# A change to a kernel

A Trainium2 kernel in Tile. Each change is traced through the code before it is run; then its result is given, and at the end why.

## The inputs

From the reference program:

~~~python
D_MODEL = 1024
BATCH = 1
SEQ = 512
DEPTH = 1
DEC_BATCH = 8
DEC_SEQ = 4
PAST_LEN = 4096
PAGE_SIZE = 128
PLE_DIM = 256
D_FF = 2816
EPS = 1e-6
SSD_HEADS = 16
SSD_HEADDIM = 64
SSD_DINNER = SSD_HEADS * SSD_HEADDIM
SSD_STATE = 128
SSD_GROUPS = 2
CONV_W = 4
SSD_CHUNK = 128
CONV_DIM = SSD_DINNER + 2 * SSD_GROUPS * SSD_STATE
HG_HEADS = 8
HG_DK = 128
HG_DV = 128
HG_WIDTH = HG_HEADS * HG_DV
HG_CHUNK = 16
D_MIX = SSD_DINNER + HG_WIDTH
D_IN_PROJ = SSD_DINNER + CONV_DIM + SSD_HEADS + 2 * HG_HEADS * HG_DK + 2 * HG_WIDTH
kernel_name = "hymba_ssd_hgrn2_macaron_step"
_drawn_inputs = setup_inputs
def setup_inputs(seed: int = 0) -> dict:
    key = jax.random.key(seed)
    ks = iter(jax.random.split(key, 40))
    f32 = jnp.float32
    nrm = lambda shape, s: jax.random.normal(next(ks), shape, f32) * s
    gain = lambda shape: 1.0 + nrm(shape, 0.02)
    dt0 = jnp.exp(jax.random.uniform(next(ks), (DEPTH, SSD_HEADS), f32, np.log(1e-3), np.log(1e-1)))
    return {
        "x_prompt": nrm((BATCH, SEQ, D_MODEL), 1.0),
        "x_sample": nrm((DEC_BATCH, DEC_SEQ, D_MODEL), 1.0),
        "state_conv": nrm((DEPTH, DEC_BATCH, CONV_W - 1, CONV_DIM), 1.0),
        "state_ssm": nrm((DEPTH, DEC_BATCH, SSD_HEADS, SSD_HEADDIM, SSD_STATE), 0.1),
        "state_hgrn": nrm((DEPTH, DEC_BATCH, HG_HEADS, HG_DK, HG_DV), 0.3),
        "p_prompt": nrm((DEPTH, BATCH, SEQ, PLE_DIM), 1.0),
        "p_sample": nrm((DEPTH, DEC_BATCH, DEC_SEQ, PLE_DIM), 1.0),
        "norm_ffn1": gain((DEPTH, D_MODEL)),
        "w_ffn1_up": nrm((DEPTH, D_MODEL, 2 * D_FF), D_MODEL ** -0.5),
        "w_ffn1_down": nrm((DEPTH, D_FF, D_MODEL), D_FF ** -0.5),
        "norm_mix": gain((DEPTH, D_MODEL)),
        "w_in": nrm((DEPTH, D_MODEL, D_IN_PROJ), D_MODEL ** -0.5),
        "conv_w": nrm((DEPTH, CONV_W, CONV_DIM), CONV_W ** -0.5),
        "conv_b": nrm((DEPTH, CONV_DIM), 0.02),
        "dt_bias": dt0 + jnp.log(-jnp.expm1(-dt0)),
        "a_log": jnp.log(jax.random.uniform(next(ks), (DEPTH, SSD_HEADS), f32, 1.0, 16.0)),
        "d_skip": gain((DEPTH, SSD_HEADS)),
        "ssd_norm": gain((DEPTH, SSD_DINNER)),
        "hg_lb_logits": nrm((DEPTH + 1, HG_HEADS * HG_DK), 0.1),
        "hg_norm": gain((DEPTH, HG_WIDTH)),
        "w_out": nrm((DEPTH, D_MIX, D_MODEL), D_MIX ** -0.5),
        "norm_ffn2": gain((DEPTH, D_MODEL)),
        "w_ffn2_up": nrm((DEPTH, D_MODEL, 2 * D_FF), D_MODEL ** -0.5),
        "w_ffn2_down": nrm((DEPTH, D_FF, D_MODEL), D_FF ** -0.5),
        "norm_ple": gain((DEPTH, D_MODEL)),
        "w_ple_gate": nrm((DEPTH, D_MODEL, D_MODEL), D_MODEL ** -0.5),
        "w_ple_proj": nrm((DEPTH, PLE_DIM, D_MODEL), PLE_DIM ** -0.5),
        "ple_post_norm": gain((DEPTH, D_MODEL)),
        "norm_final": gain((D_MODEL,)),
    }
def setup_inputs(seed=0):
    import zlib
    import numpy as np
    out = dict(_drawn_inputs(seed))
    spreads = {}
    factors = {'norm_ffn1': 4.821,
     'd_skip': 38.844,
     'ssd_norm': 28.65,
     'hg_norm': 46.838,
     'norm_ffn2': 8.0,
     'norm_ple': 64.0,
     'ple_post_norm': 64.0,
     'norm_final': 7.473}
    for name, (base, spread) in spreads.items():
        noise = np.random.default_rng([zlib.crc32(name.encode()), seed]).standard_normal(out[name].shape)
        drawn = base * np.exp(spread * noise) if base else spread * noise
        out[name] = __import__('jax').numpy.asarray(drawn.astype(out[name].dtype))
    for name, factor in factors.items():
        out[name] = (out[name] * factor).astype(out[name].dtype)
    return out
~~~

## The kernel

This version passes the check below. Parts that the changes do not touch are left out, as marked.

~~~python
from contextlib import ExitStack
import numpy as np
import concourse.bass as bass
import concourse.tile as tile
from concourse import mybir
from concourse._compat import with_exitstack
F32 = mybir.dt.float32
F32R = mybir.dt.float32r
BF16 = mybir.dt.bfloat16
AF = mybir.ActivationFunctionType
ALU = mybir.AluOpType
PSUM = bass.MemoryType.PSUM
DRAM = bass.MemoryType.DRAM
P = 128
T = 544
TP = 512
TS_ = 32
HN = 272
NB = 8
KD = 8
NFF = 22
NH = 8
EPS = 1e-6
VEC = {}
# ... lines 25 to 30 left out
NVEC = _o
UNITS = [[(0, 0), (0, 1)], [(1, 0), (1, 1)], [(2, 0)], [(2, 1)], [(3, 0)], [(3, 1)], [(4, 0)], [(4, 1)]]
CST = {}
# ... lines 34 to 38 left out
NCST = _o
@with_exitstack
def body(ctx, tc, xT, pT, hconv, hssm, hhg, vecs, csts, w1u, w1d, w_in, w_dt, w_o, w2u, w2d, w_pg, w_pp,
         y_o, conv_o, ssmp_o, hgp_o, ssms_o, hgs_o):
    nc = tc.nc
    V, A, G, PE = nc.vector, nc.scalar, nc.gpsimd, nc.tensor
    def tt(out, a, b, op, eng=None):
        (eng or V).tensor_tensor(out=out, in0=a, in1=b, op=op)
    def stt(out, a, s, b, op0, op1):
        V.scalar_tensor_tensor(out=out, in0=a, scalar=s, in1=b, op0=op0, op1=op1)
    def ts(out, a, s1, op0, s2=None, op1=None, eng=None):
        if s2 is None:
            (eng or V).tensor_scalar(out=out, in0=a, scalar1=s1, scalar2=None, op0=op0)
        else:
            (eng or V).tensor_scalar(out=out, in0=a, scalar1=s1, scalar2=s2, op0=op0, op1=op1)
    def act(out, in_, f, scale=1.0, bias=0.0, **kw):
        A.activation(out=out, in_=in_, func=f, scale=scale, bias=bias, **kw)
    def f32(t):
        return t.bitcast(F32)
    const = ctx.enter_context(tc.tile_pool(name="const", bufs=1))
    xwp = ctx.enter_context(tc.tile_pool(name="xwp", bufs=1))
    wp = ctx.enter_context(tc.tile_pool(name="wp", bufs=3))
    dram = ctx.enter_context(tc.tile_pool(name="dram", bufs=1, space=DRAM))
    cst = const.tile([P, NCST], F32, name="cst")
    vec = const.tile([P, NVEC], F32, name="vec")
    ones = const.tile([P, P], F32, name="ones")
    epsc = const.tile([P, 1], F32, name="epsc")
    nc.sync.dma_start(vec, vecs)
    G.memset(ones, 1.0)
    G.memset(epsc, EPS)
    def vc(name, i):
        o = VEC[name][0] + i
        return vec[:, o:o + 1]
    def vs(name, a=0, b=None):
        o, w = VEC[name]
        return vec[:, o + a:o + (w if b is None else b)]
    def cs(name):
        o, w = CST[name]
        return cst[:, o:o + w]
    big = ctx.enter_context(tc.tile_pool(name="big", bufs=2, space=PSUM))
    sm = ctx.enter_context(tc.tile_pool(name="sm", bufs=4, space=PSUM))
    def small():
        return sm.tile([P, 512], F32, name="ps_s", tag="s")
    def slab(src, n=KD):
        raw = wp.tile([P, 8, P], F32, name="wraw", tag="wraw", bufs=2)
        hi = wp.tile([P, 8, P], F32R, name="whi", tag="whi")
        lo = wp.tile([P, 8, P], F32R, name="wlo", tag="wlo")
        nc.sync.dma_start(raw[:, :n], src)
        A.copy(hi[:, :n], raw[:, :n])
        tt(lo[:, :n], raw[:, :n], f32(hi[:, :n]), ALU.subtract)
        return hi, lo
    def rep4(pool, a, n=P):
        t = pool.tile([P, 4, TS_], F32, name="rp4", tag="rp4", bufs=1)
        A.copy(t[:n], a.unsqueeze(1).to_broadcast([n, 4, TS_]))
        return t[:n].rearrange("p a b -> p (a b)")
    def diag8(a):
        return bass.AP(tensor=a.tensor, offset=a.offset, ap=[a.ap[0], [40, 4], [1, 8]])
    BORD = (0, 2, 4, 6, 1, 3, 5, 7)
    def mm6(ps, whi, wlo, xhi, xlo, start, stop, m=P):
        seq = ((whi, xhi), (whi, xlo), (wlo, xhi))
        for n, (w, x) in enumerate(seq):
            for hf in range(2):
                PE.matmul(ps[:m, hf, :HN], w, x[:, hf * HN:(hf + 1) * HN], start=start and n == 0,
                          stop=stop and n == 2)
    def h2(t):
        return t.rearrange("p (a b) -> p a b", a=2)
    def new_xw(tag):
        return xwp.tile([P, T], F32R, name=tag, tag="xw", bufs=16)
    def split(src, scale):
        hi = new_xw("xwh")
        lo = new_xw("xwl")
        act(hi, src, AF.Copy, scale=scale)
        stt(lo, src, scale, f32(hi), ALU.mult, ALU.subtract)
        return hi, lo
    def inv_rms(out, srcs, n):
        for hf in range(2):
            sl = slice(hf * HN, (hf + 1) * HN)
            ps = small()
            for i, src in enumerate(srcs):
                PE.matmul(ps[:, :HN], ones, src[:, sl], start=i == 0, stop=i == len(srcs) - 1)
            act(out[:, sl], ps[:, :HN], AF.Sqrt, scale=1.0 / n, bias=epsc)
        V.reciprocal(out, out)
    def rms_split(xs, nname):
        return [split(xs[k], vc(nname, k)) for k in range(KD)]
    def rms_sq(xs, sqp, pool_adds=6):
        acc = None
        for k in range(KD):
            sq = sqp.tile([P, T], F32, name="sq", tag="sq" if k else "sqa", bufs=2 if k else 1)
            act(sq, xs[k], AF.Square)
            if acc is None:
                acc = sq
            else:
                tt(acc, acc, sq, ALU.add, eng=G if k < pool_adds else V)
        return acc
    def rms_r(acc):
        r = xwp.tile([P, T], F32, name="r", tag="r", bufs=2)
        inv_rms(r, [acc], 1024)
        return r
    def ffn(xs, nname, wu, wd, fp, pre, pool_adds=6):
# ... lines 138 to 141 left out
        for j in range(NFF):
            pss = []
            for q in range(2):
                hi, lo = pre.pop(0) if pre else slab(wu[2 * j + q])
                ps = big.tile([P, 2, 512], F32, name="ps_up", tag="big")
# ... lines 147 to 152 left out
                t = fp.tile([P, T], F32, name="ft", tag="ft", bufs=4)
# ... lines 154 to 158 left out
            hh = fp.tile([P, T], F32R, name="hh", tag="h", bufs=44)
            hl = fp.tile([P, T], F32R, name="hl", tag="h", bufs=44)
            A.copy(hh, pss[1])
            tt(hl, pss[1], f32(hh), ALU.subtract)
            hs.append((hh, hl))
        for m in range(KD):
            ps = big.tile([P, 2, 512], F32, name="ps_dn", tag="big")
            for s0 in range(0, NFF, 8):
                n = min(8, NFF - s0)
                hi, lo = slab(wd[m, :, s0:s0 + n], n)
                for k in range(n):
                    kk = s0 + k
                    mm6(ps, hi[:, k], lo[:, k], hs[kk][0], hs[kk][1], kk == 0, kk == NFF - 1)
            stt(h2(xs[m]), ps[:, :, :HN], 0.5, h2(xs[m]), ALU.mult, ALU.add)
    x_sp = dram.tile([KD, P, T], F32, name="x_sp")
    acs_d = dram.tile([5, 16, P], F32, name="acs_d")
    with tc.tile_pool(name="f1", bufs=1, reuse_waits="tile") as fp:
        xs, pre = [], []
        for k in range(KD):
            t = fp.tile([P, T], F32, name=f"x{k}")
            nc.sync.dma_start(t, xT[k])
            xs.append(t)
            if k == 0:
                pre.append(slab(w1u[0]))
        pre.append(slab(w1u[1]))
        nc.sync.dma_start(cst, csts)
        ffn(xs, "n_f1", w1u, w1d, fp, pre, 0)
        for k in range(KD):
# ... lines 187 to 190 left out
    with tc.tile_pool(name="ma", bufs=20, reuse_waits="tile") as ap:
        def ring(nm, dt=F32):
            return ap.tile([P, T], dt, name=nm, tag="a")
        def proj(src):
            hi, lo = slab(src)
            ps = big.tile([P, 2, 512], F32, name="ps_in", tag="big")
            for k in range(KD):
                mm6(ps, hi[:, k], lo[:, k], xw[k][0], xw[k][1], k == 0, k == KD - 1)
            return ps
        cT = [ring(f"cT{m}") for m in range(12)]
        with ExitStack() as mix:
            dp = mix.enter_context(tc.tile_pool(name="dtp", bufs=1, reuse_waits="tile"))
            cvs = ExitStack()
            sp = cvs.enter_context(tc.tile_pool(name="cv", bufs=1, reuse_waits="tile"))
            hist = sp.tile([P, 12, 24], F32, name="hist")
            nc.scalar.dma_start(hist, hconv)
            ncv = sp.tile([P, 12, 27], F32, name="ncv")
            SO = 3 + TP
            for m in range(12):
                ps = proj(w_in[m])
                cin = sp.tile([P, SO + 7 * NB], F32, name="cin", bufs=2)
# ... lines 212 to 220 left out
                L = SO + 7 * NB - 3
                ca = sp.tile([P, SO + 7 * NB], F32, name="ca", bufs=2)
# ... lines 223 to 229 left out
            draw = sp.tile([P, KD, 16], F32, name="draw")
            dhi = sp.tile([P, KD, 16], F32R, name="dhi")
            dlo = sp.tile([P, KD, 16], F32R, name="dlo")
# ... lines 233 to 235 left out
            ps = big.tile([P, 2, 512], F32, name="ps_dt", tag="big")
            for k in range(KD):
                mm6(ps, dhi[:, k], dlo[:, k], xw[k][0], xw[k][1], k == 0, k == KD - 1, m=16)
            dtf = sp.tile([16, T], F32, name="dtf")
# ... lines 240 to 244 left out
            dx = sp.tile([P, 80], F32, name="dx")
            tt(dx, pt[:, :80], vs("dtb"), ALU.add)
            d1 = sp.tile([P, 80], F32, name="d1")
            d2 = sp.tile([P, 80], F32, name="d2")
            dq = sp.tile([P, 80], F32, name="dq")
            dt_ = dp.tile([P, 80], F32, name="dt_")
# ... lines 251 to 257 left out
            for n in range(17, 1, -2):
                stt(dq, dq, 1.0 / n, d2, ALU.add, ALU.mult)
            stt(dq, dq, 1.0, d1, ALU.add, ALU.mult)
            ts(dq, dq, 2.0, ALU.mult)
            stt(dt_, dx, 0.0, dq, ALU.max, ALU.add)
            av = sp.tile([P, 80], F32, name="av")
            act(av, vs("alog"), AF.Exp)
            da = dp.tile([P, 80], F32, name="da")
            stt(da, av, -1.0, dt_, ALU.mult, ALU.mult)
            pa = small()
            PE.matmul(pa[:, 0:64], cs("triu"), da[:, 0:64], start=True, stop=True)
            PE.matmul(pa[:, 64:80], cs("btri")[:TS_], da[:TS_, 64:80], start=True, stop=True)
            PE.matmul(pa[:, 80:144], cs("stril"), da[:, 0:64], start=True, stop=True)
            PE.matmul(pa[:, 144:160], cs("bstril")[:TS_], da[:TS_, 64:80], start=True, stop=True)
            PE.matmul(pa[:, 160:224], ones, da[:, 0:64], start=True, stop=True)
            dam = sp.tile([TS_, NB, 16], F32, name="dam")
            tt(dam, da[:TS_, 64:80].unsqueeze(1).to_broadcast([TS_, NB, 16]),
               cs("bmask")[:TS_].unsqueeze(2).to_broadcast([TS_, NB, 16]), ALU.mult)
            PE.matmul(pa[:, 224:352], ones[:TS_], dam.rearrange("p a b -> p (a b)"), start=True, stop=True)
            acs = dp.tile([P, 80], F32, name="acs")
            V.tensor_copy(acs, pa[:, :80])
            din = dp.tile([P, 80], F32, name="din")
            act(din, pa[:, :80], AF.Exp)
            dend = dp.tile([P, 80], F32, name="dend")
            act(dend, pa[:, 80:160], AF.Exp)
            cdk = dp.tile([P, 192], F32, name="cdk")
            act(cdk, pa[:, 160:352], AF.Exp)
            pr = small()
            prs = small()
            for c in range(4):
                PE.matmul(pr[:16, c * P:(c + 1) * P], da[:, 16 * c:16 * c + 16], cs("triu"), start=True, stop=True)
            PE.matmul(prs[:16, :TS_], da[:TS_, 64:80], cs("btri")[:TS_, :TS_], start=True, stop=True)
            acr = sp.tile([16, T], F32, name="acr")
            V.tensor_copy(acr[:, :TP], pr[:16])
            V.tensor_copy(acr[:, TP:], prs[:16, :TS_])
            nc.sync.dma_start(acs_d[0:4].rearrange("c h t -> h c t"), acr[:, :TP].rearrange("p (c t) -> p c t", t=P))
            nc.sync.dma_start(acs_d[4][:, :TS_], acr[:, TP:])
            cvs.close()
            sp = mix.enter_context(tc.tile_pool(name="ssd", bufs=1, reuse_waits="tile"))
            hp = mix.enter_context(tc.tile_pool(name="hg", bufs=1, reuse_waits="tile"))
            St = [sp.tile([P, 8, 64], F32, name=f"S{g}") for g in range(2)]
            def bc3(t, o, n, w, rows=P):
                return t[:rows, o:o + n].unsqueeze(2).to_broadcast([rows, n, w])
            def ssd_chunk(c, g):
                smpl = c == 4
                n = TS_ if smpl else P
                tsl = slice(c * P, c * P + n)
                co = 16 * c + 8 * g
                Bt = cT[8 + g]
                Ct = cT[10 + g]
                tri = cs("btri")[:TS_, :TS_] if smpl else cs("triu")
                E = sp.tile([P, 8, P], F32, name="E", bufs=1)
                src = acs_d[c, 8 * g:8 * g + 8, :n]
                nc.sync.dma_start(E[:n, :, :n], src.partition_broadcast(n))
                for h in range(8):
                    ts(E[:n, h, :n], E[:n, h, :n], acs[:n, co + h:co + h + 1], ALU.subtract, 0.0, ALU.min)
                act(E[:n, :, :n], E[:n, :, :n], AF.Exp)
                pc = small()
                PE.matmul(pc[:n, :n], Bt[:, tsl], Ct[:, tsl], start=True, stop=True)
                cb = sp.tile([P, P], F32, name="cb", bufs=1)
                tt(cb[:n, :n], pc[:n, :n], tri, ALU.mult)
                tt(E[:n, :, :n], E[:n, :, :n], cb[:n, :n].unsqueeze(1).to_broadcast([n, 8, n]), ALU.mult)
                px = small()
                for q in range(4):
                    xq = cT[4 * g + q][:, tsl]
                    PE.transpose(px[:, q * P:(q + 1) * P], rep4(sp, xq) if smpl else xq, cs("ident"))
                xdt = sp.tile([P, 8, 64], F32, name="xdt", bufs=1)
                xde = sp.tile([P, 8, 64], F32, name="xde", bufs=1)
                tt(xdt, px.rearrange("p (h q) -> p h q", q=64), bc3(dt_, co, 8, 64), ALU.mult)
                tt(xde, xdt, bc3(dend, co, 8, 64), ALU.mult)
                pb = small()
                PE.transpose(pb[:, :P], rep4(sp, Bt[:, tsl]) if smpl else Bt[:, tsl], cs("ident"))
                Bk = sp.tile([P, P], F32R if smpl else F32, name="Bk", bufs=1)
                A.copy(Bk, pb[:, :P])
                yk = sp.tile([P, 8, 64], F32, name="yk", bufs=1)
                pn = small()
                for h in range(8):
                    if smpl:
                        for j in range(4):
                            PE.matmul(pn[32 * j:32 * j + 32, 64 * h:64 * h + 64], E[:n, h, :n], xdt[:n, h], start=True,
                                      stop=True, tile_position=(0, 32 * j))
                    else:
                        PE.matmul(pn[:, 64 * h:64 * h + 64], E[:, h], xdt[:, h], start=True, stop=True)
                A.copy(yk, pn.rearrange("p (h q) -> p h q", q=64))
                pi = None
                if smpl:
                    for i in (32, 96):
                        tt(Bk[i:i + 32], pb[i:i + 32, :P], f32(Bk[i:i + 32]), ALU.subtract)
                    xst = sp.tile([P, 8, 64], F32R, name="xst", bufs=1)
                    A.copy(xst, xde)
                    tt(xst[64:], xde[64:], f32(xst[64:]), ALU.subtract)
                    Cm = sp.tile([P, NB, TS_], F32, name="Cm", bufs=1)
                    tt(Cm, Ct[:, tsl].unsqueeze(1).to_broadcast([P, NB, TS_]),
                       cs("bcol").rearrange("p (a b) -> p a b", b=TS_), ALU.mult)
                    Bm = sp.tile([P, NB, P], F32R, name="Bm", tag="E", bufs=1)
                    tt(Bm, f32(Bk).unsqueeze(1).to_broadcast([P, NB, P]),
                       cs("bmask").unsqueeze(2).to_broadcast([P, NB, P]), ALU.mult)
                    pi = small()
                    h0s = {}
                    for b in BORD:
                        j = b // 2
                        h0 = sp.tile([P, 512], F32, name="h0", bufs=5)
                        nc.sync.dma_start(h0, hssm[g, b])
                        h0s[b] = h0
                        PE.matmul(pi[32 * j:32 * j + 32], Cm[:, b], h0, start=b % 2 == 0, stop=b % 2 == 1,
                                  tile_position=(0, 32 * j))
                        if b in (6, 1, 3, 5, 7):
                            for bb_ in ((0, 2, 4, 6) if b == 6 else (b,)):
                                h0 = h0s.pop(bb_)
                                pu = small()
                                PE.matmul(pu, Bm[:, bb_], xst.rearrange("p h q -> p (h q)"), start=True, stop=True)
                                h3 = h0.rearrange("p (h q) -> p h q", q=64)
                                tt(h3, h3, bc3(cdk, 64 + 16 * bb_ + 8 * g, 8, 64), ALU.mult)
                                tt(h0, h0, pu, ALU.add)
                                nc.sync.dma_start(ssms_o[g, bb_], h0)
                else:
                    pst = small()
                    PE.matmul(pst, Bk, xde.rearrange("p h q -> p (h q)"), start=True, stop=True)
                    S_ = St[g]
                    p3 = pst.rearrange("p (h q) -> p h q", q=64)
                    if c == 0:
                        V.tensor_copy(S_, p3)
                    else:
                        pi = small()
                        PE.matmul(pi, Ct[:, tsl], S_.rearrange("p h q -> p (h q)"), start=True, stop=True)
                        tt(S_, S_, bc3(cdk, co, 8, 64), ALU.mult)
                        tt(S_, S_, p3, ALU.add)
                    if c == 3:
                        nc.sync.dma_start(ssmp_o[g], S_.rearrange("p h q -> p (h q)"))
                if pi is not None:
                    tt(xdt, pi.rearrange("p (h q) -> p h q", q=64), bc3(din, co, 8, 64), ALU.mult)
                    tt(yk, yk, xdt, ALU.add)
                py = small()
                yf = yk.rearrange("p h q -> p (h q)")
                for q in range(4):
                    PE.transpose(py[:, q * P:(q + 1) * P], yf[:, q * P:(q + 1) * P], cs("ident"))
                    yq, xq = py[:, q * P:(q + 1) * P], cT[4 * g + q][:, tsl]
                    if smpl:
                        yq, xq = diag8(yq), xq.rearrange("p (j t) -> p j t", t=8)
                    stt(xq, xq, vc("d_skip", 4 * g + q), yq, ALU.mult, ALU.add)
            o_hg = []
            lb = hp.tile([P, 8], F32, name="lb")
            omlb = hp.tile([P, 8], F32, name="omlb")
            lt = hp.tile([P, 8], F32, name="lt")
# ... lines 402 to 410 left out
            smask = hp.tile([P, 2, T], BF16, name="smask")
# ... lines 412 to 416 left out
            for i in range(1):
                at = hp.tile([P, 4, P], F32, name=f"att{i}")
                G.memset(at, 0.0)
                ats.append(at)
            for h in range(NH):
                base = 20 + 4 * h
                def ev(i, nm):
                    ps = proj(w_in[base + i])
                    t = hp.tile([P, T], F32, name=nm, tag=nm, bufs=1 if nm == "v" else 2)
                    tt(h2(t), ps[:, :, :HN], h2(r), ALU.mult)
                    return t
# ... lines 428 to 430 left out
                lf = hp.tile([P, T], F32, name="lf", bufs=1)
                act(lf, f, AF.Ln)
                ts(f, f, -1.0, ALU.mult, 1.0, ALU.add)
                cw = hp.tile([P, T], F32, name="cw", bufs=2)
                bb = hp.tile([P, T], F32, name="bb", bufs=2)
                V.tensor_tensor_scan(cw, smask[:, 0], lf, 0.0, op0=ALU.mult, op1=ALU.add)
                V.tensor_tensor_scan(bb, smask[:, 1], lf, 0.0, op0=ALU.mult, op1=ALU.add)
                mid = hp.tile([P, 16], F32, name="mid", bufs=2)
                V.tensor_copy(mid, cw[:, 15:TP:32])
                bm = hp.tile([P, 4, 4], F32, name="bm", bufs=2)
                V.tensor_copy(bm.rearrange("p a b -> p (a b)"), bb[:, 15:TP:32])
                ends = hp.tile([P, 12], F32, name="ends", bufs=2)
                V.tensor_copy(ends[:, 0:4], bb[:, P - 1:TP:P])
                V.tensor_copy(ends[:, 4:12], bb[:, TP + 3::4])
                cwp = cw[:, :TP].rearrange("p (a b) -> p a b", b=32)
                tt(cwp, cwp, mid.unsqueeze(2).to_broadcast([P, 16, 32]), ALU.subtract)
                q = ev(0, "q")
                act(q, q, AF.Silu)
                e1 = hp.tile([P, T], F32, name="e1", bufs=1)
# ... lines 450 to 453 left out
                e2 = hp.tile([P, T], F32, name="e2", bufs=1)
                act(e2[:, :TP], bb[:, :TP], AF.Exp)
                tt(e2[:, :TP], e2[:, :TP], q[:, :TP], ALU.mult)
                dcs = hp.tile([P, 12], F32, name="dcs", bufs=2)
                act(dcs, ends, AF.Exp)
                b4 = bb[:, TP:].rearrange("p (a b) -> p a b", b=4)
                tt(b4, ends[:, 4:12].unsqueeze(2).to_broadcast([P, 8, 4]), b4, ALU.subtract)
                act(bb[:, TP:], bb[:, TP:], AF.Exp)
                for c in range(4):
# ... lines 463 to 465 left out
                pw = hp.tile([P, 4, 9], F32, name="pw", bufs=2)
                off = [0, 0, 2, 5]
                for i in range(1, 4):
                    tt(pw[:, :, off[i]:off[i] + i + 1], bm[:, :, i:i + 1].to_broadcast([P, 4, i + 1]),
                       bm[:, :, 0:i + 1], ALU.subtract)
                act(pw, pw, AF.Exp)
                kk4 = cw[:, :TP].rearrange("p (c j s) -> p c j s", j=4, s=32)
                kps = [None]
                for i in range(1, 4):
                    kp = hp.tile([P, 4, (i + 1) * 32], F32, name=f"kp{i}", bufs=1)
                    tt(kp.rearrange("p c (j s) -> p c j s", s=32), kk4[:, :, 0:i + 1, :],
                       pw[:, :, off[i]:off[i] + i + 1].unsqueeze(3).to_broadcast([P, 4, i + 1, 32]), ALU.mult)
                    kps.append(kp)
                pat = small()
                for c in range(4):
                    for i in range(4):
                        lt_ = kk4[:, c, 0, :] if i == 0 else kps[i][:, c]
                        PE.matmul(pat[:32 * (i + 1), c * P + 32 * i:c * P + 32 * i + 32], lt_,
                                  e1[:, c * P + 32 * i:c * P + 32 * i + 32], start=True, stop=True)
                at = ats[0]
                pat4 = pat.rearrange("p (c t) -> p c t", t=P)
                for i in range(4):
                    n = 32 * (i + 1)
                    tt(at[:n, :, 32 * i:n], pat4[:n, :, 32 * i:n],
                       cs("triu")[:n, 32 * i:n].unsqueeze(1).to_broadcast([n, 4, 32]), ALU.mult)
                v = ev(2, "v")
                vk = hp.tile([P, 4, P], F32, name="vk", bufs=1)
                kk = hp.tile([P, 4, P], F32, name="kk", bufs=1)
                pv = small()
                pk = small()
                for c in range(4):
                    PE.transpose(pv[:, c * P:(c + 1) * P], v[:, c * P:(c + 1) * P], cs("ident"))
                for c in range(4):
                    PE.transpose(pk[:, c * P:(c + 1) * P], bb[:, c * P:(c + 1) * P], cs("ident"))
                A.copy(vk.rearrange("p a b -> p (a b)"), pv)
                A.copy(kk.rearrange("p a b -> p (a b)"), pk)
                pvs = small()
                PE.transpose(pvs[:, 0:P], rep4(hp, v[:, TP:]), cs("ident"))
                PE.transpose(pvs[:, P:2 * P], rep4(hp, bb[:, TP:]), cs("ident"))
                vks = hp.tile([TS_, P], F32, name="vks", bufs=1)
                A.copy(vks, pvs[:TS_, :P])
                vst = hp.tile([P, 2, P], F32R, name="vst", bufs=1)
                A.copy(vst.rearrange("p a b -> p (a b)"), pvs[:, :2 * P])
                for i in (32, 96):
                    tt(vst[i:i + 32, 0], pvs[i:i + 32, :P], f32(vst[i:i + 32, 0]), ALU.subtract)
                tt(vst[64:, 1], pvs[64:, P:2 * P], f32(vst[64:, 1]), ALU.subtract)
                po = small()
                S = None
                for c in range(4):
                    PE.matmul(po[:, c * P:(c + 1) * P], at[:, c], vk[:, c], start=True, stop=c == 0)
                    if c:
                        PE.matmul(po[:, c * P:(c + 1) * P], e2[:, c * P:(c + 1) * P], S, start=False, stop=True)
                    psS = small()
                    PE.matmul(psS[:, :P], kk[:, c], vk[:, c], start=True, stop=True)
                    Sn = hp.tile([P, P], F32, name="S", bufs=2)
                    if S is None:
                        V.tensor_copy(Sn, psS[:, :P])
                    else:
                        stt(Sn, S, dcs[:, c:c + 1], psS[:, :P], ALU.mult, ALU.add)
                    S = Sn
                nc.sync.dma_start(hgp_o[h], S)
                ss = hp.tile([P, 8], F32, name="ss", bufs=2)
                G.memset(ss, 1.0)
                on = hp.tile([P, 5, P], F32, name="on", bufs=1)
                for c in range(4):
                    act(on[:, c], po[:, c * P:(c + 1) * P], AF.Square, accum_out=ss[:, c:c + 1])
                s0 = hp.tile([P, NB, P], F32, name="s0", bufs=1)
                nc.sync.dma_start(s0, hhg[h])
                pas = small()
                PE.matmul(pas[:TS_, :TS_], cw[:, TP:], e1[:, TP:], start=True, stop=True)
                qm = hp.tile([P, NB, TS_], F32, name="qm", bufs=1)
                tt(qm, e1[:, TP:].unsqueeze(1).to_broadcast([P, NB, TS_]),
                   cs("bcol").rearrange("p (a b) -> p a b", b=TS_), ALU.mult)
                ass = hp.tile([TS_, TS_], F32, name="ass", bufs=2)
                tt(ass, pas[:TS_, :TS_], cs("btri")[:TS_, :TS_], ALU.mult)
                pos = pas[:, P:2 * P]
                for j in range(4):
                    PE.matmul(pos[32 * j:32 * j + 32], ass, vks, start=True, stop=False, tile_position=(0, 32 * j))
                for b in BORD:
                    j = b // 2
                    PE.matmul(pos[32 * j:32 * j + 32], qm[:, b], s0[:, b], start=False, stop=b % 2 == 1,
                              tile_position=(0, 32 * j))
                act(on[:, 4], pos, AF.Square, accum_out=ss[:, 4:5])
                vb = hp.tile([P, NB, P], F32R, name="vb", bufs=1)
                tt(vb, f32(vst[:, 0]).unsqueeze(1).to_broadcast([P, NB, P]),
                   cs("bmask").unsqueeze(2).to_broadcast([P, NB, P]), ALU.mult)
                for hf in range(2):
                    pu = small()
                    PE.matmul(pu, vst[:, 1], vb[:, 4 * hf:4 * hf + 4].rearrange("p a b -> p (a b)"), start=True,
                              stop=True)
                    for i in range(4):
                        b = 4 * hf + i
                        stt(s0[:, b], s0[:, b], dcs[:, 4 + b:5 + b], pu[:, i * P:(i + 1) * P], ALU.mult, ALU.add)
                nc.sync.dma_start(hgs_o[h], s0)
                og = ev(3, "og")
                act(og, og, AF.Silu)
                act(ss[:, :5], ss[:, :5], AF.Sqrt, scale=1.0 / P, bias=epsc)
                V.reciprocal(ss[:, :5], ss[:, :5])
                tt(on[:, 0:4], po.rearrange("p (c t) -> p c t", t=P), ss[:, 0:4].unsqueeze(2).to_broadcast([P, 4, P]),
                   ALU.mult)
                ts(on[:, 4], pos, ss[:, 4:5], ALU.mult)
                poT = small()
                for c in range(4):
                    PE.transpose(poT[:, c * P:(c + 1) * P], on[:, c], cs("ident"))
                PE.transpose(pas[:, 2 * P:3 * P], on[:, 4], cs("ident"))
                oh = ring(f"oh{h}")
                stt(oh[:, :TP], poT, vc("hg_norm", h), og[:, :TP], ALU.mult, ALU.mult)
                stt(oh[:, TP:].rearrange("p (j t) -> p j t", t=8), diag8(pas[:, 2 * P:3 * P]), vc("hg_norm", h),
                    og[:, TP:].rearrange("p (j t) -> p j t", t=8), ALU.mult, ALU.mult)
                o_hg.append(oh)
                for c, g in UNITS[h]:
                    ssd_chunk(c, g)
        xp2 = ctx.enter_context(tc.tile_pool(name="x2", bufs=1, side="right", reuse_waits="tile"))
        with tc.tile_pool(name="mx", bufs=1, reuse_waits="tile") as xp:
            xs = []
            for k in range(KD):
                t = xp2.tile([P, T], F32, name=f"xb{k}")
# ... lines 583 to 585 left out
            for k in range(8):
                hi = xp.tile([P, T], F32R, name="ohh", tag="ohl", bufs=16)
                lo = xp.tile([P, T], F32R, name="ohl", tag="ohl", bufs=16)
                A.copy(hi, o_hg[k])
                tt(lo, o_hg[k], f32(hi), ALU.subtract)
                mo.append((hi, lo))
            for g in range(2):
                sqs = []
                for q in range(4):
                    m = 4 * g + q
                    ps = proj(w_in[12 + m])
                    z = xp.tile([P, T], F32, name="z", bufs=2)
                    tt(h2(z), ps[:, :, :HN], h2(r), ALU.mult)
                    act(z, z, AF.Silu)
                    tt(cT[m], cT[m], z, ALU.mult)
                    sq = xp.tile([P, T], F32, name="ysq", tag="ysq", bufs=3)
                    act(sq, cT[m], AF.Square)
                    if q:
                        tt(sqs[0], sqs[0], sq, ALU.add, eng=G if q < 3 else V)
                    else:
                        sqs.append(sq)
                rg = xp.tile([P, T], F32, name="rg", bufs=2)
                inv_rms(rg, sqs, 512)
                for q in range(4):
                    m = 4 * g + q
                    tt(cT[m], cT[m], rg, ALU.mult)
                    mo.append(split(cT[m], vc("ssd_norm", m)))
            for m in range(KD):
                xt = xs[m]
                ps = big.tile([P, 2, 512], F32, name="ps_wo", tag="big")
                for s in range(2):
                    hi, lo = slab(w_o[m, :, 8 - 8 * s:16 - 8 * s])
                    for k in range(8):
                        kk_ = 8 * s + k
                        mm6(ps, hi[:, k], lo[:, k], mo[kk_][0], mo[kk_][1], kk_ == 0, kk_ == 15)
                tt(h2(xt), ps[:, :, :HN], h2(xt), ALU.add)
    with tc.tile_pool(name="f2", bufs=1, reuse_waits="tile") as fp:
        ffn(xs, "n_f2", w2u, w2d, fp, [])
# ... lines 624 to 626 left out
        for k in range(2):
            t = fp.tile([P, T], F32, name="pt", tag="ft", bufs=4)
            nc.scalar.dma_start(t, pT[k])
            hi = fp.tile([P, T], F32R, name="pth", tag="h", bufs=44)
            lo = fp.tile([P, T], F32R, name="ptl", tag="h", bufs=44)
            A.copy(hi, t)
            tt(lo, t, f32(hi), ALU.subtract)
            ph.append((hi, lo))
        es = []
        eacc = None
        for q in range(2):
            hi, lo = slab(w_pp[q])
            for mm in range(4):
                ps = big.tile([P, 2, 512], F32, name="ps_e", tag="big")
                for k in range(2):
                    mm6(ps, hi[:, 2 * mm + k], lo[:, 2 * mm + k], ph[k][0], ph[k][1], k == 0, k == 1)
                e = fp.tile([P, T], F32, name="e", tag="h", bufs=44)
                V.tensor_copy(h2(e), ps[:, :, :HN])
                es.append(e)
                sq = fp.tile([P, T], F32, name="esq", tag="h", bufs=44)
# ... lines 647 to 651 left out
        re = fp.tile([P, T], F32, name="re", tag="h", bufs=44)
# ... lines 653 to 655 left out
        for m in range(KD):
            hi, lo = slab(w_pg[m])
            ps = big.tile([P, 2, 512], F32, name="ps_pg", tag="big")
# ... lines 659 to 661 left out
            t = fp.tile([P, T], F32, name="gt", tag="ft", bufs=4)
# ... lines 663 to 666 left out
            sq = fp.tile([P, T], F32, name="sq", tag="sq" if m else "sqa", bufs=2 if m else 1)
# ... lines 668 to 673 left out
        for m in range(KD):
            yo = fp.tile([P, T], F32, name="yo", tag="ft", bufs=4)
            stt(yo, xs[m], vc("n_fin", m), rf, ALU.mult, ALU.mult)
            nc.sync.dma_start(y_o[m], yo)
_INS = ["xT", "pT", "hconv", "hssm", "hhg", "vecs", "csts", "w1u", "w1d", "w_in", "w_dt", "w_o", "w2u",
        "w2d", "w_pg", "w_pp"]
_OUTS = [("y", (KD, P, T)), ("conv", (P, 12, 27)), ("ssmp", (2, P, 512)), ("hgp", (NH, P, P)),
         ("ssms", (2, NB, P, 512)), ("hgs", (NH, P, NB, P))]
def _shape_constants():
    s = np.arange(P)
    out = np.zeros((P, NCST), np.float32)
    def put(name, a):
        o, w = CST[name]
        out[:a.shape[0], o:o + w] = a
# ... lines 688 to 692 left out
    put("btri", np.tile(same & (q[:, None] <= q[None, :]), (1, 4)))
    put("bstril", np.tile(same & (q[:, None] > q[None, :]), (1, 4)))
# ... lines 695 to 697 left out
def _tiles(w, order=None):
    k, m = w.shape
    return w.reshape(k // P, P, m // P, P).transpose(2, 1, 0, 3)
def _layout(i):
# ... lines 702 to 709 left out
    rep = lambda v: np.broadcast_to(np.tile(np.asarray(v).reshape(16), 5)[None], (P, 80))
# ... lines 711 to 718 left out
    def up(w):
        t = _tiles(w)
        return np.stack([t[:NFF], t[NFF:]], 1).reshape(2 * NFF, P, KD, P)
# ... lines 722 to 733 left out
def kernel(**inputs):
# ... lines 735 to 740 left out
    for name in _INS:
        arr = np.ascontiguousarray(lay[name])
        arrays[f"in_{name}"] = arr
        args.append(nc.dram_tensor(f"in_{name}", arr.shape, mybir.dt.from_np(arr.dtype), kind="ExternalInput").ap())
    for name, shape in _OUTS:
        args.append(nc.dram_tensor(f"out_{name}", shape, F32, kind="ExternalOutput").ap())
# ... lines 747 to 761 left out
~~~

## The check

Each version is built for the chip and then run in the instruction-level simulator with its race detector on. The run must end, and the outputs must be finite and agree with the reference within bounds. A version can fail by a data race, a semaphore race, a deadlock, NaN or inf, wrong values, a read of memory that it has not written, or a refusal by the build. The simulator fills memory that was never written with NaN and refuses most reads of bytes that still belong to an earlier tile. Tile gives a tile its slot at its first write; tiles of one tag take their slots in the order in which the code first writes them, while other ready work may be reordered; a deadlock over slots is found when the kernel is built. The race detector takes semaphore waits and drains, with what follows from them, as order. Queue order serves between TensorE's matmuls and transposes, except in the row-tile case below; on another engine it does not order a compute instruction's write after an earlier compute instruction's read, whatever the distance. It also counts as data races, when nothing orders them, two engines on one PSUM bank and 32-partition quadrant, reads included; two matmuls from different row tiles of one tiling mode into one bank and quadrant; and two Pool instructions in which different Q7 cores both read or both write the same 16 partitions, the cores being counted from each operand's start partition. A wait on an engine's compute instruction covers its earlier compute instructions. Most reads of SBUF or PSUM bytes last written under another tensor's name are refused, padding included.

## Change 1, to the kernel above

~~~diff
--- before.py
+++ after.py
@@ -63,6 +63,8 @@
     vec = const.tile([P, NVEC], F32, name="vec")
     ones = const.tile([P, P], F32, name="ones")
     epsc = const.tile([P, 1], F32, name="epsc")
+    cdk = const.tile([P, 192], F32, name="cdk")
+    dcs8 = const.tile([P, NH, 12], F32, name="dcs8")
     nc.sync.dma_start(vec, vecs)
     G.memset(ones, 1.0)
     G.memset(epsc, EPS)
@@ -172,6 +174,9 @@
             stt(h2(xs[m]), ps[:, :, :HN], 0.5, h2(xs[m]), ALU.mult, ALU.add)
     x_sp = dram.tile([KD, P, T], F32, name="x_sp")
     acs_d = dram.tile([5, 16, P], F32, name="acs_d")
+    bk_d = dram.tile([2, P, P], F32, name="bk_d")
+    xst_d = dram.tile([2, P, 512], F32, name="xst_d")
+    vst_d = dram.tile([NH, P, 2 * P], F32, name="vst_d")
     with tc.tile_pool(name="f1", bufs=1, reuse_waits="tile") as fp:
         xs, pre = [], []
         for k in range(KD):
@@ -280,7 +285,6 @@
             act(din, pa[:, :80], AF.Exp)
             dend = dp.tile([P, 80], F32, name="dend")
             act(dend, pa[:, 80:160], AF.Exp)
-            cdk = dp.tile([P, 192], F32, name="cdk")
             act(cdk, pa[:, 160:352], AF.Exp)
             pr = small()
             prs = small()
@@ -309,14 +313,13 @@
                 E = sp.tile([P, 8, P], F32, name="E", bufs=1)
                 src = acs_d[c, 8 * g:8 * g + 8, :n]
                 nc.sync.dma_start(E[:n, :, :n], src.partition_broadcast(n))
-                for h in range(8):
-                    ts(E[:n, h, :n], E[:n, h, :n], acs[:n, co + h:co + h + 1], ALU.subtract, 0.0, ALU.min)
+                tt(E[:n, :, :n], E[:n, :, :n], acs[:n, co:co + 8].unsqueeze(2).to_broadcast([n, 8, n]), ALU.subtract)
                 act(E[:n, :, :n], E[:n, :, :n], AF.Exp)
                 pc = small()
                 PE.matmul(pc[:n, :n], Bt[:, tsl], Ct[:, tsl], start=True, stop=True)
                 cb = sp.tile([P, P], F32, name="cb", bufs=1)
                 tt(cb[:n, :n], pc[:n, :n], tri, ALU.mult)
-                tt(E[:n, :, :n], E[:n, :, :n], cb[:n, :n].unsqueeze(1).to_broadcast([n, 8, n]), ALU.mult)
+                stt(E[:n, :, :n], E[:n, :, :n], 1.0, cb[:n, :n].unsqueeze(1).to_broadcast([n, 8, n]), ALU.min, ALU.mult)
                 px = small()
                 for q in range(4):
                     xq = cT[4 * g + q][:, tsl]
@@ -327,7 +330,7 @@
                 tt(xde, xdt, bc3(dend, co, 8, 64), ALU.mult)
                 pb = small()
                 PE.transpose(pb[:, :P], rep4(sp, Bt[:, tsl]) if smpl else Bt[:, tsl], cs("ident"))
-                Bk = sp.tile([P, P], F32R if smpl else F32, name="Bk", bufs=1)
+                Bk = sp.tile([P, P], F32, name="Bk", bufs=1)
                 A.copy(Bk, pb[:, :P])
                 yk = sp.tile([P, 8, 64], F32, name="yk", bufs=1)
                 pn = small()
@@ -341,35 +344,18 @@
                 A.copy(yk, pn.rearrange("p (h q) -> p h q", q=64))
                 pi = None
                 if smpl:
-                    for i in (32, 96):
-                        tt(Bk[i:i + 32], pb[i:i + 32, :P], f32(Bk[i:i + 32]), ALU.subtract)
-                    xst = sp.tile([P, 8, 64], F32R, name="xst", bufs=1)
-                    A.copy(xst, xde)
-                    tt(xst[64:], xde[64:], f32(xst[64:]), ALU.subtract)
                     Cm = sp.tile([P, NB, TS_], F32, name="Cm", bufs=1)
                     tt(Cm, Ct[:, tsl].unsqueeze(1).to_broadcast([P, NB, TS_]),
                        cs("bcol").rearrange("p (a b) -> p a b", b=TS_), ALU.mult)
-                    Bm = sp.tile([P, NB, P], F32R, name="Bm", tag="E", bufs=1)
-                    tt(Bm, f32(Bk).unsqueeze(1).to_broadcast([P, NB, P]),
-                       cs("bmask").unsqueeze(2).to_broadcast([P, NB, P]), ALU.mult)
+                    nc.sync.dma_start(bk_d[g], Bk)
+                    nc.sync.dma_start(xst_d[g], xde.rearrange("p h q -> p (h q)"))
                     pi = small()
-                    h0s = {}
                     for b in BORD:
                         j = b // 2
-                        h0 = sp.tile([P, 512], F32, name="h0", bufs=5)
+                        h0 = sp.tile([P, 512], F32, name="h0", bufs=4)
                         nc.sync.dma_start(h0, hssm[g, b])
-                        h0s[b] = h0
                         PE.matmul(pi[32 * j:32 * j + 32], Cm[:, b], h0, start=b % 2 == 0, stop=b % 2 == 1,
                                   tile_position=(0, 32 * j))
-                        if b in (6, 1, 3, 5, 7):
-                            for bb_ in ((0, 2, 4, 6) if b == 6 else (b,)):
-                                h0 = h0s.pop(bb_)
-                                pu = small()
-                                PE.matmul(pu, Bm[:, bb_], xst.rearrange("p h q -> p (h q)"), start=True, stop=True)
-                                h3 = h0.rearrange("p (h q) -> p h q", q=64)
-                                tt(h3, h3, bc3(cdk, 64 + 16 * bb_ + 8 * g, 8, 64), ALU.mult)
-                                tt(h0, h0, pu, ALU.add)
-                                nc.sync.dma_start(ssms_o[g, bb_], h0)
                 else:
                     pst = small()
                     PE.matmul(pst, Bk, xde.rearrange("p h q -> p (h q)"), start=True, stop=True)
@@ -454,7 +440,7 @@
                 e2 = hp.tile([P, T], F32, name="e2", bufs=1)
                 act(e2[:, :TP], bb[:, :TP], AF.Exp)
                 tt(e2[:, :TP], e2[:, :TP], q[:, :TP], ALU.mult)
-                dcs = hp.tile([P, 12], F32, name="dcs", bufs=2)
+                dcs = dcs8[:, h]
                 act(dcs, ends, AF.Exp)
                 b4 = bb[:, TP:].rearrange("p (a b) -> p a b", b=4)
                 tt(b4, ends[:, 4:12].unsqueeze(2).to_broadcast([P, 8, 4]), b4, ALU.subtract)
@@ -502,13 +488,9 @@
                 pvs = small()
                 PE.transpose(pvs[:, 0:P], rep4(hp, v[:, TP:]), cs("ident"))
                 PE.transpose(pvs[:, P:2 * P], rep4(hp, bb[:, TP:]), cs("ident"))
-                vks = hp.tile([TS_, P], F32, name="vks", bufs=1)
-                A.copy(vks, pvs[:TS_, :P])
-                vst = hp.tile([P, 2, P], F32R, name="vst", bufs=1)
+                vst = hp.tile([P, 2, P], F32, name="vst", bufs=1)
                 A.copy(vst.rearrange("p a b -> p (a b)"), pvs[:, :2 * P])
-                for i in (32, 96):
-                    tt(vst[i:i + 32, 0], pvs[i:i + 32, :P], f32(vst[i:i + 32, 0]), ALU.subtract)
-                tt(vst[64:, 1], pvs[64:, P:2 * P], f32(vst[64:, 1]), ALU.subtract)
+                vks = vst[:TS_, 0]
                 po = small()
                 S = None
                 for c in range(4):
@@ -546,17 +528,7 @@
                     PE.matmul(pos[32 * j:32 * j + 32], qm[:, b], s0[:, b], start=False, stop=b % 2 == 1,
                               tile_position=(0, 32 * j))
                 act(on[:, 4], pos, AF.Square, accum_out=ss[:, 4:5])
-                vb = hp.tile([P, NB, P], F32R, name="vb", bufs=1)
-                tt(vb, f32(vst[:, 0]).unsqueeze(1).to_broadcast([P, NB, P]),
-                   cs("bmask").unsqueeze(2).to_broadcast([P, NB, P]), ALU.mult)
-                for hf in range(2):
-                    pu = small()
-                    PE.matmul(pu, vst[:, 1], vb[:, 4 * hf:4 * hf + 4].rearrange("p a b -> p (a b)"), start=True,
-                              stop=True)
-                    for i in range(4):
-                        b = 4 * hf + i
-                        stt(s0[:, b], s0[:, b], dcs[:, 4 + b:5 + b], pu[:, i * P:(i + 1) * P], ALU.mult, ALU.add)
-                nc.sync.dma_start(hgs_o[h], s0)
+                nc.sync.dma_start(vst_d[h], vst.rearrange("p a b -> p (a b)"))
                 og = ev(3, "og")
                 act(og, og, AF.Silu)
                 act(ss[:, :5], ss[:, :5], AF.Sqrt, scale=1.0 / P, bias=epsc)
@@ -598,19 +570,68 @@
                     tt(h2(z), ps[:, :, :HN], h2(r), ALU.mult)
                     act(z, z, AF.Silu)
                     tt(cT[m], cT[m], z, ALU.mult)
-                    sq = xp.tile([P, T], F32, name="ysq", tag="ysq", bufs=3)
+                    sq = xp.tile([P, T], F32, name="ysq", tag="ysq", bufs=2)
                     act(sq, cT[m], AF.Square)
                     if q:
                         tt(sqs[0], sqs[0], sq, ALU.add, eng=G if q < 3 else V)
                     else:
                         sqs.append(sq)
-                rg = xp.tile([P, T], F32, name="rg", bufs=2)
+                rg = xp.tile([P, T], F32, name="rg", bufs=1)
                 inv_rms(rg, sqs, 512)
                 for q in range(4):
                     m = 4 * g + q
                     tt(cT[m], cT[m], rg, ALU.mult)
                     mo.append(split(cT[m], vc("ssd_norm", m)))
+            def ssm_update(g):
+                xde = xp.tile([P, 512], F32, name="xde", bufs=1)
+                bkf = xp.tile([P, P], F32, name="bkf", bufs=1)
+                nc.sync.dma_start(xde, xst_d[g])
+                nc.sync.dma_start(bkf, bk_d[g])
+                xst = xp.tile([P, 512], F32R, name="xst", bufs=1)
+                Bk = xp.tile([P, P], F32R, name="Bk", bufs=1)
+                A.copy(Bk, bkf)
+                for i in (32, 96):
+                    tt(Bk[i:i + 32], bkf[i:i + 32], f32(Bk[i:i + 32]), ALU.subtract)
+                A.copy(xst, xde)
+                tt(xst[64:], xde[64:], f32(xst[64:]), ALU.subtract)
+                Bm = xp.tile([P, NB, P], F32R, name="Bm", tag="um", bufs=1)
+                tt(Bm, f32(Bk).unsqueeze(1).to_broadcast([P, NB, P]),
+                   cs("bmask").unsqueeze(2).to_broadcast([P, NB, P]), ALU.mult)
+                for b in range(NB):
+                    h0 = xp.tile([P, 512], F32, name="h0", bufs=2)
+                    nc.sync.dma_start(h0, hssm[g, b])
+                    pu = small()
+                    PE.matmul(pu, Bm[:, b], xst, start=True, stop=True)
+                    h3 = h0.rearrange("p (h q) -> p h q", q=64)
+                    tt(h3, h3, cdk[:, 64 + 16 * b + 8 * g:72 + 16 * b + 8 * g].unsqueeze(2).to_broadcast([P, 8, 64]),
+                       ALU.mult)
+                    tt(h0, h0, pu, ALU.add)
+                    nc.sync.dma_start(ssms_o[g, b], h0)
+            def hg_update(h):
+                vsf = xp.tile([P, 2, P], F32, name="vsf", bufs=1)
+                nc.sync.dma_start(vsf.rearrange("p a b -> p (a b)"), vst_d[h])
+                vst = xp.tile([P, 2, P], F32R, name="vst", bufs=1)
+                A.copy(vst, vsf)
+                for i in (32, 96):
+                    tt(vst[i:i + 32, 0], vsf[i:i + 32, 0], f32(vst[i:i + 32, 0]), ALU.subtract)
+                tt(vst[64:, 1], vsf[64:, 1], f32(vst[64:, 1]), ALU.subtract)
+                s0 = xp.tile([P, NB, P], F32, name="s0", bufs=1)
+                nc.sync.dma_start(s0, hhg[h])
+                vb = xp.tile([P, NB, P], F32R, name="vb", tag="um", bufs=1)
+                tt(vb, f32(vst[:, 0]).unsqueeze(1).to_broadcast([P, NB, P]),
+                   cs("bmask").unsqueeze(2).to_broadcast([P, NB, P]), ALU.mult)
+                for hf in range(2):
+                    pu = small()
+                    PE.matmul(pu, vst[:, 1], vb[:, 4 * hf:4 * hf + 4].rearrange("p a b -> p (a b)"), start=True,
+                              stop=True)
+                    for i in range(4):
+                        b = 4 * hf + i
+                        stt(s0[:, b], s0[:, b], dcs8[:, h, 4 + b:5 + b], pu[:, i * P:(i + 1) * P], ALU.mult, ALU.add)
+                nc.sync.dma_start(hgs_o[h], s0)
             for m in range(KD):
+                hg_update(m)
+                if m < 2:
+                    ssm_update(m)
                 xt = xs[m]
                 ps = big.tile([P, 2, 512], F32, name="ps_wo", tag="big")
                 for s in range(2):
~~~

### Trace

1. The diff, in order.
   - `const` gains `cdk` [P,192] and `dcs8` [P,8,12].
   - `dram` gains `bk_d`, `xst_d` and `vst_d`.
   - `cdk` leaves `dp`.
   - In `ssd_chunk`, the eight subtract-and-min instructions become one subtract; the min moves after the `Exp`, inside the `stt` with `cb`.
   - `Bk` is always F32.
   - The sample branch loses `xst`, `Bm` and the state update. It gains two DMA stores, and `h0` goes from 5 buffers to 4.
   - `dcs` becomes a view of `dcs8`.
   - `vst` becomes F32, `vks` becomes a view of it, and `vb` with its update is replaced by a store to `vst_d`.
   - `ysq` goes from 3 buffers to 2 and `rg` from 2 to 1.
   - `ssm_update` and `hg_update` appear in pool `mx`, called in the output-projection loop.

2. `cdk`. `act(cdk, pa[:, 160:352], AF.Exp)` writes all 192 columns before any use. `bc3(cdk, co, 8, 64)` reads up to 48+8+8 = 64. The update reads `64 + 16*b + 8*g` onward; at b=7, g=1 that is 184:192, the last columns. The bytes exist under that name.

3. `dcs8`. At head h, `act(dcs, ends, AF.Exp)` fills all 12 columns of row h. `hg_update(m)` reads `dcs8[:, h, 4 + b:5 + b]`, for b=7 column 11. All eight heads have run before `mx` opens.

4. DRAM round trips. `bk_d[g]` and `xst_d[g]` are stored for chunk 4 only, at heads 6 and 7 (`UNITS` (4,0) and (4,1)). `vst_d[h]` is stored for h=0..7. Are the bytes complete? `Bk` is copied from `pb[:, :P]`, where `rep4` made 4×32 rows, so 128 partitions are written. `xde` covers 128 partitions and 512 columns. `vst` holds 256 columns. The loads come later on tiles of the same names, so Tile records the read after the write and places a completion wait, which the Trainium skill's DMA page requires. Closed.

5. Split arithmetic. Before: strips 32–63 and 96–127 of `Bk` held the low part, and `xst[64:]` held the low part. Now `bkf` is the F32 copy of the same PSUM data, and the code subtracts the rounded part at i=32 and 96, then on `xst[64:]`. The products hi·hi, lo·hi, hi·lo and lo·lo are the same. `vst` slot 0 and slot 1 follow the same pattern. `vks = vst[:TS_, 0]` is unrounded F32, as the removed copy was. Both SBUF inputs of each subtract start at the same partition (32, 96 or 64), so the two-quadrant condition of the Vector page is not met.

6. Slots. `ysq` with 2: q=0 takes one slot and is held as `sqs[0]`; q=1 takes the other, freed by its add; q=2 and q=3 reuse it. At g=1, q=0 finds that slot or the first. `rg` with 1: g=1 writes after g=0's four multiplies, which wait for nothing of g=1. Tag `um` alternates in code order: `vb`(0), `Bm`(0), `vb`(1), `Bm`(1), `vb`(2) to `vb`(7); each is freed by its matmuls. `h0` with 4 in the sample branch is freed by one matmul each, so 8 trips run. `s0` with 1 waits for its own store. `small` gives one bank per `pu`, freed by `tt` or `stt`. No cycle is seen.

7. Space at `mx`, per partition:
   - `xwp`: 18×2176 = 39168.
   - `wp`: 8×4096 = 32768.
   - `ma`: 20×2176 = 43520.
   - `x2`: 8×2176 = 17408.
   - `mx`: `ohl` 34816; `z`, `ysq` and `rg` 10880; new tiles 2048+512+2048+512+4096+4096+1024+1024+4096 = 19456.

   The sum is 198016. Against about 208 KiB, about 14,800 B remain for `const`, whose `NCST` and `NVEC` widths stand on lines left out. The printed names suggest a small fraction of that, so a refusal is not shown.

8. Operands. `acs[:n, co:co + 8].unsqueeze(2).to_broadcast([n, 8, n])` is a three-dim read with step 0, legal on VectorE. `stt` takes immediate 1.0 and a step-0 `cb`. The DMA operands are contiguous.

9. The moved min. Before: subtract, then min 0, then `Exp`, so the exponent never exceeded 0. Now `act(E[:n, :, :n], E[:n, :, :n], AF.Exp)` sees acs[t] − acs[s] with s on the partition. For s > t this is positive. How large? `da = -exp(alog)*dt`, with `a_log` giving 1..16 and dt0 log-uniform in 1e-3..1e-1. The projection adds about unit normal noise, so dt averages about 1.6·dt0. For a=12 and dt0=0.06, a step takes about 1.1, and 127 steps about 145. `Exp` in fp32 overflows above about 88.7. The condition a·dt0 > about 0.43 holds for roughly one head in seven, so among 16 heads at least one is very likely.

10. What becomes of the inf? `stt(..., 1.0, cb, ALU.min, ALU.mult)` first takes min(inf, 1) = 1, then multiplies by `cb`, which `triu` has zeroed for s > t, giving 0. For s ≤ t the exponent is ≤ 0 and the min changes nothing. So no NaN forms, and the outputs are the former ones. In the sample chunk, n=32, cross-sequence entries are masked by `btri` in the same way. The inf nevertheless stands in `E` between the `Exp` and the `stt`, on every chunk whose head decays strongly.

11. Does a transient inf fail? The check counts NaN or inf among the failures, and category E includes one "on the way". The Trainium skill's ScalarE page gives exp's special results but does not say what a simulator does with an overflow. If only outputs are tested, step 10 closes it.

12. Races. The only new Pool work is none; `G` keeps the `ysq` adds at q=1 and q=2. New PSUM tiles are whole banks from `small`. PE to VectorE order on `pu` comes from Tile.

13. Weighing. The DRAM round trips, slots, indices and arithmetic close. The one effect certain enough to appear on every schedule is the inf written by `Exp` ahead of the min, in the first chunks. The forecast leans to a failure on a non-finite intermediate value, with a pass as the close alternative, since step 10 shows that the final numbers survive.

Verdict before the run: it produces NaN or inf (chance of passing: 45 in 100).

### Result

The version produced NaN or inf.

~~~text
NonfiniteError: dt.float32@E_5496_set:[[1024, 128], [1, 1024]]_acted has 139 nonfinite elements, 0.106048583984375%
~~~

## Trying a fix

Steps 9 to 11 found it: the message's `E`, [128, 1024] after its activation, holds 139 nonfinite elements (0.106%), the overflow of `Exp` ahead of the moved min. The repair must bound the exponent before `Exp`; one wide min at 0 does so and keeps the eight-instruction loop gone.

~~~diff
--- before.py
+++ after.py
@@ -315,4 +315,5 @@
                 nc.sync.dma_start(E[:n, :, :n], src.partition_broadcast(n))
                 tt(E[:n, :, :n], E[:n, :, :n], acs[:n, co:co + 8].unsqueeze(2).to_broadcast([n, 8, n]), ALU.subtract)
+                ts(E[:n, :, :n], E[:n, :, :n], 0.0, ALU.min)
                 act(E[:n, :, :n], E[:n, :, :n], AF.Exp)
                 pc = small()
@@ -320,5 +321,5 @@
                 cb = sp.tile([P, P], F32, name="cb", bufs=1)
                 tt(cb[:n, :n], pc[:n, :n], tri, ALU.mult)
-                stt(E[:n, :, :n], E[:n, :, :n], 1.0, cb[:n, :n].unsqueeze(1).to_broadcast([n, 8, n]), ALU.min, ALU.mult)
+                tt(E[:n, :, :n], E[:n, :, :n], cb[:n, :n].unsqueeze(1).to_broadcast([n, 8, n]), ALU.mult)
                 px = small()
                 for q in range(4):
~~~

Every exponent reaching `Exp` is at most 0, so its results stay near or below 1 and the masked product with `cb` is as in the passing kernel. No tile, slot or byte is added, and Tile orders the extra in-place VectorE write. The remaining risk is a second fault in the later, previously unreached parts: the DRAM round trips or the updates in `mx`. The trace of these closes, so a pass is likely. Chance of passing: 87 in 100.

The patched version passed the check.

The passing run confirms that bounding the exponent before `Exp` removes the nonfinite write, and this check finds no second fault behind it; the patched version was not run on a chip. The patch cures the overflow itself, adding no waiting beyond the in-place chain on `E`. It gives up the fused min in the `stt` and adds one wide `ts` per chunk; the wide subtract stays. Restoring `tt` was not tested alone.

## Why change 1 failed

The rule that decides is that a nonfinite value that an activation writes on the way fails, even where a later min and mask remove it. It comes from the message; the stated check lists NaN or inf without saying where. Before the change the `ALU.min` with 0.0 stood ahead of `Exp`, so no argument exceeded 0. On a chip the code's arithmetic gives min(inf, 1) = 1 and finite outputs, so likely only the checker objects; not run.

The trace in hindsight. The forecast was right. Step 9 decided it, by following the argument of `Exp` without the min, and step 11 kept the transient inf as a failure in itself. Step 11 cites a "category E" that includes an inf "on the way"; the printed check has no such words and lists only NaN or inf. Step 7 calls the `const` tiles "a small fraction" of about 14,800 B; the `cst` tables that the printed lines use (904 columns, 3616 B) with `ones`, `cdk` and `dcs8` already take 5280 B, more than a third, though the conclusion stands. Step 13 says "in the first chunks"; the message names one full-width `E` tile and no chunk number, so that was a guess. The first result settles step 11's doubt and, since the version built, the space left open in step 7. The patched version's pass bears out the round trips, slots and split arithmetic of steps 4 to 6 under this check.

To carry over. When a clamp is moved from before an `Exp` to after it, bound the unclamped argument over the masked half as well: this check fails on any nonfinite value that the activation writes, even where later instructions would remove it.
